# A change to a kernel

A Trainium2 kernel in Tile. Each change is traced through the code before it is run; then its result is given, and at the end why.

## The inputs

From the reference program:

~~~python
D_MODEL = 1024
BATCH = 1
SEQ = 256
DEPTH = 1
CHUNK = 64
Q_BLOCK = 128
MEM_LEN = 256
MEM_HEADS = 4
MEM_DIM = D_MODEL // MEM_HEADS
FOX_DIM = 64
FOX_W = D_MODEL // 4
FOX_HEADS = FOX_W // FOX_DIM
DIFF_QK_DIM = 32
DIFF_V_DIM = 2 * DIFF_QK_DIM
DIFF_W = D_MODEL // 4
DIFF_HEADS = DIFF_W // DIFF_V_DIM
HGRN_DIM = 128
HGRN_W = D_MODEL - FOX_W - DIFF_W
HGRN_HEADS = HGRN_W // HGRN_DIM
MIX_W = FOX_W + DIFF_W + HGRN_W
IN_SIZES = (FOX_W, FOX_W, FOX_W, FOX_HEADS, DIFF_W, DIFF_W, DIFF_W, HGRN_W, HGRN_W, HGRN_W, HGRN_W)
IN_W = sum(IN_SIZES)
N_EXPERTS = 16
N_GROUPS = 4
EXPERTS_PER_GROUP = N_EXPERTS // N_GROUPS
TOP_K = 2
EXPERT_FF = D_MODEL // 2
ALPHA = (2 * DEPTH) ** 0.25
BETA = (8 * DEPTH) ** -0.25
LN_EPS = 1e-5
kernel_name = 'hybrid_fox_diff_hgrn2_moe_encoder'
_drawn_inputs = setup_inputs
def setup_inputs(seed: int = 0) -> dict:
    key = jax.random.key(seed)
    ks = jax.random.split(key, 26)
    f32 = jnp.float32
    def nrm(k, shape, scale):
        return jax.random.normal(k, shape, f32) * scale
    d = D_MODEL
    return {
        'x': nrm(ks[0], (BATCH, SEQ, d), 1.0),
        'mem': nrm(ks[1], (BATCH, MEM_LEN, d), 1.0),
        'ln_in_g': 1.0 + nrm(ks[2], (d,), 0.02),
        'ln_in_b': nrm(ks[3], (d,), 0.02),
        'w_in': nrm(ks[4], (DEPTH, d, IN_W), d ** -0.5),
        'fox_fb': jax.random.uniform(ks[5], (DEPTH, FOX_HEADS), f32, 1.0, 3.0),
        'lam_q1': nrm(ks[6], (DEPTH, DIFF_QK_DIM), 0.1),
        'lam_k1': nrm(ks[7], (DEPTH, DIFF_QK_DIM), 0.1),
        'lam_q2': nrm(ks[8], (DEPTH, DIFF_QK_DIM), 0.1),
        'lam_k2': nrm(ks[9], (DEPTH, DIFF_QK_DIM), 0.1),
        'diff_norm_g': 1.0 + nrm(ks[10], (DEPTH, DIFF_V_DIM), 0.02),
        'hgrn_lb': nrm(ks[11], (DEPTH, HGRN_W), 0.1),
        'hgrn_norm_g': 1.0 + nrm(ks[12], (DEPTH, HGRN_DIM), 0.02),
        'w_out': nrm(ks[13], (DEPTH, MIX_W, d), BETA * MIX_W ** -0.5),
        'mem_wq': nrm(ks[14], (DEPTH, d, d), d ** -0.5),
        'mem_wk': nrm(ks[15], (DEPTH, d, d), d ** -0.5),
        'mem_wv': nrm(ks[16], (DEPTH, d, d), d ** -0.5),
        'mem_wo': nrm(ks[17], (DEPTH, d, d), BETA * d ** -0.5),
        'router_w': nrm(ks[18], (d, N_EXPERTS), d ** -0.5),
        'router_b': nrm(ks[19], (N_EXPERTS,), 0.01),
        'w1': nrm(ks[20], (DEPTH, N_EXPERTS, d, EXPERT_FF), d ** -0.5),
        'w3': nrm(ks[21], (DEPTH, N_EXPERTS, d, EXPERT_FF), d ** -0.5),
        'w2': nrm(ks[22], (DEPTH, N_EXPERTS, EXPERT_FF, d), BETA * EXPERT_FF ** -0.5),
        'ln_g': 1.0 + nrm(ks[23], (DEPTH, 3, d), 0.02),
        'ln_b': nrm(ks[24], (DEPTH, 3, d), 0.02),
    }
def setup_inputs(seed=0):
    import zlib
    import numpy as np
    out = dict(_drawn_inputs(seed))
    spreads = {}
    factors = {'lam_q1': 2.692,
     'lam_k1': 2.687,
     'lam_k2': 8.0,
     'diff_norm_g': 3.487,
     'hgrn_norm_g': 3.507}
    for name, (base, spread) in spreads.items():
        noise = np.random.default_rng([zlib.crc32(name.encode()), seed]).standard_normal(out[name].shape)
        drawn = base * np.exp(spread * noise) if base else spread * noise
        out[name] = jnp.asarray(drawn.astype(out[name].dtype))
    for name, factor in factors.items():
        out[name] = (out[name] * factor).astype(out[name].dtype)
    return out
~~~

## The kernel

This version passes the check below. Parts that the changes do not touch are left out, as marked.

~~~python
import math
from contextlib import ExitStack
import concourse.bass as bass
import concourse.tile as tile
from concourse import mybir
from concourse.masks import make_identity
from concourse._compat import with_exitstack
F32 = mybir.dt.float32
F32R = mybir.dt.float32r
BF = mybir.dt.bfloat16
I32 = mybir.dt.int32
AF = mybir.ActivationFunctionType
OP = mybir.AluOpType
AX = mybir.AxisListType
PSUM = bass.MemoryType.PSUM
P = 128
T = 256
D = 1024
KT = 8
NE = 16
FF = 512
CAP = 64
ALPHA = 2.0 ** 0.25
IALPHA = 1.0 / ALPHA
EPS = 1e-5
LAM_INIT = 0.2
NEG = -1e30
SLOT = 8 * 260
@with_exitstack
def encoder_kernel(
    ctx: ExitStack,
    tc: tile.TileContext,
    x, mem, ln_in_g, ln_in_b, w_in, fox_fb, lam_q1, lam_k1, lam_q2, lam_k2,
# ... lines 34 to 37 left out
):
    nc = tc.nc
    V, S, G, TE = nc.vector, nc.scalar, nc.gpsimd, nc.tensor
    def tap(name, ap):
        if dbg is not None and name in dbg:
            nc.sync.dma_start(dbg[name], ap)
    x, mem, w_in, w_out = x[0], mem[0], w_in[0], w_out[0]
    mem_wq, mem_wk, mem_wv, mem_wo = mem_wq[0], mem_wk[0], mem_wv[0], mem_wo[0]
    w1, w3, w2 = w1[0], w3[0], w2[0]
    out = out[0]
    const = ctx.enter_context(tc.tile_pool(name="const", bufs=1))
    small = ctx.enter_context(tc.tile_pool(name="small", bufs=4))
    keep = ctx.enter_context(tc.tile_pool(name="keep", bufs=1))
    ringa = ctx.enter_context(tc.tile_pool(name="ringa", bufs=1))
    p1 = ctx.enter_context(tc.tile_pool(name="p1", bufs=4, space=PSUM))
    p2 = ctx.enter_context(tc.tile_pool(name="p2", bufs=2, space=PSUM))
    ws = ctx.enter_context(tc.tile_pool(name="ws", bufs=1))
    xa_ctx = ExitStack()
    xa = xa_ctx.enter_context(tc.tile_pool(name="xa", bufs=1))
    mix_ctx = ExitStack()
    mix = mix_ctx.enter_context(tc.tile_pool(name="mix", bufs=1, side="right"))
    NA, NB_, NC_ = 3, 5, 5
    cnt = [0]
    class Ring:
        def __init__(self, slots):
            self.slots, self.pos = slots, 0
        def next(self):
            pool, tag = self.slots[self.pos % len(self.slots)]
            self.pos += 1
            cnt[0] += 1
            return pool.tile([P, SLOT], F32, tag=tag, name=f"w_{cnt[0]}")
    ring = Ring([(ringa, f"wa{i}") for i in range(NA)])
    def t8(dt=F32):
        cnt[0] += 1
        return xa.tile([P, KT, T], dt, tag="t8", name=f"t8_{cnt[0]}", bufs=6)
    def sm(shape, name, dt=F32):
        cnt[0] += 1
        return small.tile(shape, dt, tag=f"sm_{'_'.join(map(str, shape))}_{dt}", name=f"{name}_{cnt[0]}")
    def ps1(name):
        cnt[0] += 1
        return p1.tile([P, 512], F32, tag="p1", name=f"{name}_{cnt[0]}")
    def ps2(name):
        cnt[0] += 1
        return p2.tile([P, 1024], F32, tag="p2", name=f"{name}_{cnt[0]}")
    xz = keep.tile([P, 2, D], F32, tag="xz", name="xz")
    for tb in range(2):
        nc.sync.dma_start(xz[:, tb, :], x[tb * P:(tb + 1) * P, :])
    vecs = const.tile([66, P], F32, tag="vecs", name="vecs")
    S.dma_start(vecs[0:8, :], ln_in_g.rearrange("(a p) -> a p", p=P))
    S.dma_start(vecs[8:16, :], ln_in_b.rearrange("(a p) -> a p", p=P))
    S.dma_start(vecs[16:40, :], ln_g[0].rearrange("l (a p) -> (l a) p", p=P))
    S.dma_start(vecs[40:64, :], ln_b[0].rearrange("l (a p) -> (l a) p", p=P))
    S.dma_start(vecs[64:65, :], hgrn_norm_g)
    S.dma_start(vecs[65:66, 0:64], diff_norm_g)
    S.dma_start(vecs[65:66, 64:128], diff_norm_g)
    def load_w(src, c0, n):
        t = ring.next()
        nc.sync.dma_start(
            t[:, :KT * n].rearrange("p (k n) -> p k n", k=KT),
            src[:, c0:c0 + n].rearrange("(k p) n -> p k n", p=P),
        )
        return t, n
    S.preload_act_table_set("natural_log_exp_and_others")
    ident = const.tile([P, P], F32, tag="ident", name="ident")
    make_identity(nc, ident)
    identb = const.tile([P, P], BF, tag="identb", name="identb")
    make_identity(nc, identb)
    epsc = const.tile([P, 2], F32, tag="epsc", name="epsc")
    G.memset(epsc[:, 0:1], EPS)
    G.memset(epsc[:, 1:2], EPS * IALPHA * IALPHA)
    rowU = mix.tile([P, 2, P], F32, tag="rowU", name="rowU")
    G.memset(rowU, 1.0)
    G.affine_select(out=rowU[:, 0, :], in_=rowU[:, 0, :], compare_op=OP.is_ge, fill=0.0,
                    base=0, pattern=[[1, P]], channel_multiplier=-1)
    rowG = mix.tile([P, 2, P], F32, tag="rowG", name="rowG")
# ... lines 113 to 115 left out
    foxm = mix.tile([P, 2, 2, P], BF, tag="foxm", name="foxm")
# ... lines 117 to 120 left out
    dfm = mix.tile([P, 3, P], BF, tag="dfm", name="dfm")
# ... lines 122 to 124 left out
    LEVELS = [128, 64, 32, 16, 8, 4, 2]
    lmask = {}
    for B in LEVELS:
        h = B // 2
        m = mix.tile([P, P // B, B], BF, tag=f"lm{B}", name=f"lm{B}")
# ... lines 130 to 136 left out
    ones_seg = mix.tile([P, 8, 64], BF, tag="ones_seg", name="ones_seg")
    G.memset(ones_seg, 1.0)
    G.memset(ones_seg[:, :, 0:1], 0.0)
    strict = const.tile([P, 2, P], BF, tag="strict", name="strict")
# ... lines 141 to 143 left out
    iota1 = const.tile([P, CAP], F32, tag="iota1", name="iota1")
    G.iota(iota1, pattern=[[1, CAP]], base=1, channel_multiplier=0,
           allow_small_or_imprecise_dtypes=True)
    tiew = const.tile([P, 4], F32, tag="tiew", name="tiew")
    G.iota(tiew, pattern=[[-1, 4]], base=4, channel_multiplier=0,
           allow_small_or_imprecise_dtypes=True)
    iota16 = const.tile([P, NE], F32, tag="iota16", name="iota16")
    G.iota(iota16, pattern=[[1, NE]], base=0, channel_multiplier=0,
           allow_small_or_imprecise_dtypes=True)
    rw = const.tile([P, KT, 32], F32, tag="rw", name="rw")
    G.memset(rw, 0.0)
    G.dma_start(rw[:, :, 0:NE], router_w.rearrange("(k p) e -> p k e", p=P))
    rb = const.tile([P, NE], F32, tag="rb", name="rb")
    G.dma_start(rb, router_b.unsqueeze(0).to_broadcast([P, NE]))
    fb = const.tile([P, 4], F32, tag="fb", name="fb")
    G.dma_start(fb, fox_fb.to_broadcast([P, 4]))
    lamv = const.tile([P, 4, 32], F32, tag="lamv", name="lamv")
    for i, a in enumerate((lam_q1, lam_k1, lam_q2, lam_k2)):
        G.dma_start(lamv[:, i, :], a.to_broadcast([P, 32]))
    vc = const.tile([P, 66], F32, tag="vc", name="vc")
    vps = ps1("vps")
    TE.transpose(vps[:, :66], vecs, ident[:66, :66])
    V.tensor_copy(vc, vps[:, :66])
    dg8 = const.tile([P, 1], F32, tag="dg8", name="dg8")
    V.tensor_scalar_mul(dg8, vc[:, 65:66], 1.0 - LAM_INIT)
    def gcol(ln, kt):
        return vc[:, kt:kt + 1] if ln < 0 else vc[:, 16 + 8 * ln + kt:17 + 8 * ln + kt]
    def bcol(ln, kt):
        return vc[:, 8 + kt:9 + kt] if ln < 0 else vc[:, 40 + 8 * ln + kt:41 + 8 * ln + kt]
    def bcast_rows(ln, gb):
        for i in range(2):
            src = (ln_in_g, ln_in_b)[i].unsqueeze(0) if ln < 0 else (ln_g, ln_b)[i][0, ln:ln + 1, :]
            row = keep.tile([1, D], F32, tag="row", name=f"row{ln}_{i}")
            G.dma_start(row, src)
            G.partition_broadcast(gb[:, i, :], row)
        return gb
    def rsqrt(dst, v, eps_ap, eps, n):
        l = sm([P, n], "rs_l")
        S.activation(l, v, AF.Ln, bias=eps_ap)
        S.activation(dst, l, AF.Exp, scale=-0.5)
        a = sm([P, n], "rs_a")
        V.scalar_tensor_tensor(a, v, eps, dst, op0=OP.add, op1=OP.mult)
        V.tensor_mul(a, a, dst)
        V.tensor_scalar(a, a, -0.5, 1.5, op0=OP.mult, op1=OP.add)
        V.tensor_mul(dst, dst, a)
    def ln_norm(z, eps_i, eps, chunk=512):
        n = D // chunk
        st = sm([P, n, 6], "st")
        for c in range(n):
            V.bn_stats(st[:, c, :], z[:, c * chunk:(c + 1) * chunk])
        mv = sm([P, 2], "mv")
        V.bn_aggr(mv, st)
        r = sm([P, 1], "rstd")
        rsqrt(r, mv[:, 1:2], epsc[:, eps_i:eps_i + 1], eps, 1)
        V.tensor_scalar(z, z, mv[:, 0:1], r, op0=OP.subtract, op1=OP.mult)
    def do_split(full, a, k0, k1, c0, c1):
        hi, lo = a
        S.copy(hi[:, k0:k1, c0:c1], full)
        V.tensor_sub(lo[:, k0:k1, c0:c1], full, hi[:, k0:k1, c0:c1].bitcast(F32))
    def to_T(src, ln, a, tb, full=None, raw=False):
        c0, c1 = tb * P, (tb + 1) * P
        for half in range(2):
            k0, k1 = half * 4, half * 4 + 4
            ps = ps1("tr")
            for kt in range(k0, k1):
                TE.transpose(ps[:, (kt - k0) * P:(kt - k0 + 1) * P], src[:, kt * P:(kt + 1) * P], ident)
            if full is None:
                cnt[0] += 1
                f = ws.tile([P, 4, P], F32, tag="tf", name=f"tf_{cnt[0]}", bufs=2)
            else:
                f = full[:, k0:k1, c0:c1]
            if raw:
                i = ps.rearrange("p (k t) -> p k t", k=4)
                if half == 0:
                    S.copy(f, i)
                else:
                    V.tensor_copy(f, i)
            else:
                for kt in range(k0, k1):
                    if half == 0:
                        S.activation(f[:, kt - k0, :], ps[:, (kt - k0) * P:(kt - k0 + 1) * P], AF.Identity,
                                     scale=gcol(ln, kt), bias=bcol(ln, kt))
                    else:
                        V.tensor_scalar(f[:, kt - k0, :], ps[:, (kt - k0) * P:(kt - k0 + 1) * P],
                                        gcol(ln, kt), bcol(ln, kt), op0=OP.mult, op1=OP.add)
            if a is not None:
                do_split(f, a, k0, k1, c0, c1)
    def split_w(wt):
        t, n = wt
        cnt[0] += 1
        wh = ws.tile([P, SLOT], F32R, tag="wh", name=f"wh_{cnt[0]}", bufs=2)
        wl = ws.tile([P, SLOT], F32R, tag="wl", name=f"wl_{cnt[0]}", bufs=2)
        for half in range(2):
            sl = slice(half * 4 * n, (half + 1) * 4 * n)
            S.copy(wh[:, sl], t[:, sl])
            V.tensor_sub(wl[:, sl], t[:, sl], wh[:, sl].bitcast(F32))
        return tuple(a[:, :KT * n].rearrange("p (k n) -> p k n", k=KT) for a in (wh, wl))
    def proj_a(o, w, cb, a):
        wh, wl = w
        ah, al = a
        c = slice(cb * P, (cb + 1) * P)
        for kt in range(KT):
            TE.matmul(o, wh[:, kt, c], ah[:, kt, :], start=(kt == 0), stop=False)
            TE.matmul(o, wh[:, kt, c], al[:, kt, :], start=False, stop=False)
        for kt in range(KT):
            TE.matmul(o, wl[:, kt, c], ah[:, kt, :], start=False, stop=(kt == KT - 1))
    def proj_b(o, w, tb, a, order=range(KT)):
        wh, wl = w
        ah, al = a
        c = slice(tb * P, (tb + 1) * P)
        order = list(order)
        for kt in order:
            TE.matmul(o, ah[:, kt, c], wh[:, kt, :], start=(kt == order[0]), stop=False)
            TE.matmul(o, al[:, kt, c], wh[:, kt, :], start=False, stop=False)
        for kt in order:
            TE.matmul(o, ah[:, kt, c], wl[:, kt, :], start=False, stop=(kt == order[-1]))
    LOGEXP, SILU = "natural_log_exp_and_others", "silu_and_others"
    def preload(name):
        tc.keep_in_program_order(S.preload_act_table_set(name))
    def pair():
        return t8(F32R), t8(F32R)
    def act(dt=F32R):
        cnt[0] += 1
        return ws.tile([P, KT, T], dt, tag="act", name=f"act_{cnt[0]}", bufs=2)
    jobs = []
    n_load, n_split = [0], [0]
    def add_job(src, c0, n, fn):
        jobs.append([src, c0, n, fn, None])
    def ahead(loads, splits):
        while n_load[0] < min(loads, len(jobs)):
            j = jobs[n_load[0]]
            j[4] = load_w(*j[:3])
            n_load[0] += 1
        while n_split[0] < min(splits, len(jobs)):
            j = jobs[n_split[0]]
            j[4] = split_w(j[4])
            n_split[0] += 1
    done = [0]
    def run(n=1):
        for _ in range(n):
            i = done[0]
            ahead(i + 4, i + 2)
            jobs[i][3](jobs[i][4])
            done[0] += 1
    def rows2(t):
        return t.rearrange("p k t -> p (k t)").rearrange("p (b c) -> p b c", b=2)
    def job_a(dst, a, evac):
        def fn(w):
            ps = ps1("pa")
            for cb in range(2):
                proj_a(ps[:, cb * T:(cb + 1) * T], w, cb, a)
            evac(dst, ps.rearrange("p (a t) -> p a t", a=2))
        return fn
    def job_b(dst, a, evac):
        def fn(w):
            ps = ps1("pb")
            for tb in range(2):
                proj_b(ps[:, tb * 256:(tb + 1) * 256], w, tb, a)
            evac(dst, ps.rearrange("p (a t) -> p a t", a=2))
        return fn
    def silu(dst, src):
        S.activation(dst, src, AF.Silu)
# ... lines 306 to 310 left out
    hc = mix.tile([P, 4, T], F32, tag="hc", name="hc")
# ... lines 312 to 314 left out
    fq = mix.tile([P, 2, T], F32, tag="fq", name="fq")
    fk = mix.tile([P, 2, T], F32, tag="fk", name="fk")
    fv = mix.tile([P, 2, 256], F32, tag="fv", name="fv")
    dq = mix.tile([P, 2, T], F32, tag="dq", name="dq")
    dk = mix.tile([P, 2, T], F32, tag="dk", name="dk")
    dv = mix.tile([P, 2, 256], F32, tag="dv", name="dv")
    lf = sm([P, 2, 4], "lf")
    def w6(name, dt=F32):
        cnt[0] += 1
        return mix.tile([P, 1536], dt, tag="w6", name=f"{name}_{cnt[0]}", bufs=4)
# ... lines 325 to 346 left out
    def job_fv(w):
        for tb in range(2):
            ps = ps1("fv")
            proj_b(ps[:, :260], w, tb, hT)
            V.tensor_copy(fv[:, tb, :], ps[:, :256])
            V.tensor_add(lf[:, tb, :], ps[:, 256:260], fb)
        fe = sm([P, 2, 4], "fe")
        S.activation(fe, lf, AF.Abs)
        S.activation(fe, fe, AF.Exp, scale=-1.0)
        S.activation(fe, fe, AF.Ln, bias=1.0)
        V.scalar_tensor_tensor(lf, lf, 0.0, fe, op0=OP.min, op1=OP.subtract)
    mv_holder = []
    def job_mv(i):
        def fn(w):
            if not mv_holder:
                mv_holder.append(rows2(t8()))
            job_b(mv_holder[0][:, :, 256 * i:256 * i + 256], memT, V.tensor_copy)(w)
        return fn
    def job_mk(i):
        return job_a(kT[:, 2 * i:2 * i + 2, :], memT, S.copy)
# ... lines 367 to 382 left out
    def res_jobs(wsrc, a, order):
        zp = []
        def half(i, tb, w):
            if not zp:
                zp.extend([ps2("z0"), ps2("z1")])
            c = slice(256 * i, 256 * i + 256)
            proj_b(zp[tb][:, c], w, tb, a, order)
            V.scalar_tensor_tensor(xz[:, tb, c], zp[tb][:, c], IALPHA, h[:, tb, c],
                                   op0=OP.mult, op1=OP.add)
        hold = []
        def job(i):
            def fn(w):
                if i < 2:
                    half(i, 0, w)
                    half(i, 1, w)
                elif i == 2:
                    half(2, 0, w)
                    hold.append(w)
                else:
                    half(3, 0, w)
                    half(2, 1, hold[0])
                    half(3, 1, w)
# ... lines 405 to 409 left out
    yTs, h1T, at, qT = [], [], [], []
# ... lines 411 to 414 left out
    def job_mq(i):
        def fn(w):
            if not qT:
                qT.append(t8())
            job_a(qT[0][:, 2 * i:2 * i + 2, :], h1T, S.copy)(w)
        return fn
# ... lines 421 to 423 left out
    h = keep.tile([P, 2, D], F32, tag="h", name="h")
    mt = rows2(t8())
    for tb in range(2):
        nc.sync.dma_start(mt[:, tb, :], mem[tb * P:(tb + 1) * P, :])
    ahead(2, 0)
    for tb in range(2):
        to_T(mt[:, tb, :], 0, memT, tb, raw=True)
    ahead(3, 1)
    gb = bcast_rows(-1, rows2(t8()))
    for tb in range(2):
# ... lines 434 to 436 left out
    for tb in range(2):
# ... lines 438 to 442 left out
    A = hA[:, :1024].rearrange("p (n t) -> p n t", n=8)
    A01 = hA[:, 1024:1536].rearrange("p (n t) -> p n t", n=4)
    G.memset(hA[:, :1024], 0.0)
    def bc(ap, n):
        return ap.to_broadcast(list(ap.shape[:-1]) + [n])
    def apply_level(Sps, mask):
        V.copy_predicated(A, mask.bitcast(mybir.dt.int16).unsqueeze(1).to_broadcast([P, 8, P]),
                          Sps.rearrange("p (n t) -> p n t", n=8))
    def level_x(B):
        X = w6(f"X{B}")[:, :1024]
# ... lines 453 to 478 left out
    def hgrn_diag():
        sp = ps2("Sd")
        kf, qf = (a.rearrange("p a t -> p (a t)") for a in (hk, hq))
        for n in range(8):
            c = slice(n * P, (n + 1) * P)
            TE.matmul(sp[:, c], kf[:, c], qf[:, c], start=True, stop=True)
        apply_level(sp, identb)
    def hgrn_256():
        X = level_x(256)
        sp1 = ps1("S256")
        for n in range(4):
            TE.matmul(sp1[:, n * P:(n + 1) * P], X[:, n * T:n * T + P], X[:, n * T + P:(n + 1) * T],
                      start=True, stop=True)
        S.copy(A01, sp1.rearrange("p (n t) -> p n t", n=4))
    def hgrn_level(B):
        X = level_x(B)
        sp = ps2(f"S{B}")
        for n in range(8):
            c = slice(n * P, (n + 1) * P)
            TE.matmul(sp[:, c], X[:, c], X[:, c], start=True, stop=True)
        apply_level(sp, lmask[B])
    def hgrn_out(tb):
# ... lines 501 to 519 left out
        for n in range(4):
            TE.transpose(pt[:, n * P:(n + 1) * P], yo[:, n * P:(n + 1) * P], ident)
        V.tensor_scalar(yT[:, 4:8, tb * P:(tb + 1) * P], pt.rearrange("p (n t) -> p n t", n=4),
                        vc[:, 64:65], None, op0=OP.mult)
    def softmax_rows(ps_view, dst_view, nh, scale, name):
        mx = sm([P, nh], name + "mx")
        V.reduce_max(mx, ps_view, axis=AX.X)
        nm = sm([P, nh], name + "nm")
        V.tensor_scalar_mul(nm, mx, -scale)
        se = sm([P, nh], name + "se")
        for i in range(nh):
            S.activation(dst_view[:, i], ps_view[:, i], AF.Exp, scale=scale,
                         bias=nm[:, i:i + 1], accum_out=se[:, i:i + 1])
        r = sm([P, nh], name + "r")
        V.reciprocal(r, se)
        return r
    fox = {}
    def fox_bias():
        L = w6("L").rearrange("p (h a t) -> p h a t", h=4, a=3)
        for hd in range(4):
            G.tensor_scalar(L[:, hd, 0:2, :], rowU, lf[:, 0, hd:hd + 1], None, op0=OP.mult)
            G.tensor_scalar(L[:, hd, 2, :], rowU[:, 0, :], lf[:, 1, hd:hd + 1], None, op0=OP.mult)
        fox["L"] = L
        PT = w6("PT")
        fox["PT0"] = PT[:, :1024].rearrange("p (h t) -> p h t", h=4)
        fox["PT1"] = PT[:, 1024:1536].rearrange("p (h t) -> p h t", h=4)
    def fox_block(tb):
        L, PT0, PT1 = fox["L"], fox["PT0"], fox["PT1"]
        ns = P * (tb + 1)
        psl = ps2("fl")
        tq = slice(tb * P, (tb + 1) * P)
        banks = [psl[:, par * 512:par * 512 + 2 * ns] for par in range(2)]
        for par in range(2):
            bv = banks[par]
            mrhs = foxm[:, :, 1, :] if tb == 0 else foxm.rearrange("p a b t -> p (a b t)")
            TE.matmul(bv if tb else bv.rearrange("p (a t) -> p a t", a=2), identb, mrhs,
                      start=True, stop=False)
        for pr in range(2):
            for par in range(2):
                rows = slice(64 * par, 64 * par + 64)
                TE.matmul(banks[par][:, pr * ns:(pr + 1) * ns], fq[rows, pr, tq], fk[rows, pr, :ns],
                          start=False, stop=False)
# ... lines 562 to 576 left out
        V.reduce_max(mx, psv, axis=AX.X)
# ... lines 578 to 586 left out
        for hh in range(4):
            V.tensor_scalar(pv[:, hh, :], pv[:, hh, :], r[:, hh:hh + 1], None, op0=OP.mult)
        for sb in range(tb + 1):
            pt = ps1("fpt")
            for hh in range(4):
                TE.transpose(pt[:, hh * P:(hh + 1) * P], pv[:, hh, sb * P:(sb + 1) * P], ident)
            ptv = pt.rearrange("p (h t) -> p h t", h=4)
            if sb == 0:
# ... lines 595 to 597 left out
    def fox_out():
        PT0, PT1 = fox["PT0"], fox["PT1"]
        for pr in range(2):
            py = ps1("fy")
            for par in range(2):
                hd, hh = 2 * pr + par, 2 * par + pr
                o = py[64 * par:64 * par + 64, :T]
                TE.matmul(o, fv[:, 0, hd * 64:(hd + 1) * 64], PT0[:, hh, :], start=True, stop=False)
                TE.matmul(o[:, P:T], fv[:, 1, hd * 64:(hd + 1) * 64], PT1[:, hh, :],
                          start=False, stop=True)
            V.tensor_copy(yT[:, pr, :], py[:, :T])
    DSC = 32 ** -0.5
    dst = {}
    def diff_prep():
        lp = sm([P, 2, 32], "lp")
        V.tensor_mul(lp[:, 0, :], lamv[:, 0, :], lamv[:, 1, :])
        V.tensor_mul(lp[:, 1, :], lamv[:, 2, :], lamv[:, 3, :])
        ls = sm([P, 2], "ls")
        V.reduce_sum(ls, lp, axis=AX.X)
        S.activation(ls, ls, AF.Exp)
        lam = sm([P, 1], "lam")
        V.scalar_tensor_tensor(lam, ls[:, 0:1], LAM_INIT, ls[:, 1:2], op0=OP.add, op1=OP.subtract)
        dst["lam"] = lam
    def diff_head(hd):
        lam = dst["lam"]
        j, hj = hd // 2, hd % 2
        psl = ps2("dl")
        for m in range(2):
            TE.matmul(psl[:, m * 512:m * 512 + 384], identb, dfm.rearrange("p a t -> p (a t)"),
                      start=True, stop=False)
        for m in range(2):
            i = 2 * hj + m
            rows = slice(32 * i, 32 * i + 32)
            bv = psl[:, m * 512:m * 512 + 384]
            TE.matmul(bv[:, 0:128], dq[rows, j, 0:128], dk[rows, j, 0:128],
                      start=False, stop=False, tile_position=(32 * i, 0))
            TE.matmul(bv[:, 128:384], dq[rows, j, 128:256], dk[rows, j, :],
                      start=False, stop=True, tile_position=(32 * i, 0))
        e = w6("de")[:, :768].rearrange("p (m c) -> p m c", m=2)
        psv = psl.rearrange("p (m c) -> p m c", m=2)
        rr = []
        for tb in range(2):
            c = slice(0, 128) if tb == 0 else slice(128, 384)
            rr.append(softmax_rows(psv[:, :, c], e[:, :, c], 2, DSC, f"d{tb}"))
        for tb in range(2):
            c = slice(0, 128) if tb == 0 else slice(128, 384)
            r2 = sm([P, 1], "r2")
            V.tensor_mul(r2, rr[tb][:, 1:2], lam)
            V.tensor_scalar(e[:, 1, c], e[:, 1, c], r2, None, op0=OP.mult)
            V.scalar_tensor_tensor(e[:, 0, c], e[:, 0, c], rr[tb][:, 0:1], e[:, 1, c],
                                   op0=OP.mult, op1=OP.subtract)
        dT = w6("dT")[:, :384]
        pt = ps1("dpt")
        for q, c0 in enumerate((0, 128, 256)):
            TE.transpose(pt[:, q * P:(q + 1) * P], e[:, 0, c0:c0 + P], ident)
        S.copy(dT, pt[:, :384])
        dyp = ps1("dy")
        rows = slice(64 * hj, 64 * hj + 64)
        o = dyp[rows, :T]
        TE.matmul(o, dv[:, 0, hd * 64:(hd + 1) * 64], dT[:, 0:256], start=True, stop=False)
        TE.matmul(o[:, P:T], dv[:, 1, hd * 64:(hd + 1) * 64], dT[:, 256:384],
                  start=False, stop=True)
        if hj == 0:
            dst[j] = w6("dy")
        S.copy(dst[j][rows, :T], o)
    def diff_norm(j):
        sq = dst[j]
        y, s2 = sq[:, :T], sq[:, 1024:1024 + T]
        V.tensor_mul(s2, y, y)
        pm = ps1("dms")
        TE.matmul(pm[:, :T], blk1, s2, start=True, stop=True)
        ms, rs, a = sq[:, 256:512], sq[:, 512:768], sq[:, 768:1024]
        V.tensor_scalar_add(ms, pm[:, :T], EPS)
# ... lines 671 to 673 left out
        V.tensor_mul(a, a, rs)
        V.tensor_scalar(a, a, -0.5, 1.5, op0=OP.mult, op1=OP.add)
        V.tensor_mul(rs, rs, a)
        V.scalar_tensor_tensor(yT[:, 2 + j, :], y, dg8, rs, op0=OP.mult, op1=OP.mult)
    blk1 = mix.tile([P, P], F32, tag="blk1", name="blk1")
    G.memset(blk1, 0.0)
    for i in range(2):
        G.memset(blk1[64 * i:64 * i + 64, 64 * i:64 * i + 64], 1.0 / 64)
    def split_y(k0):
        if not yTs:
            yTs.extend((act(), act()))
        do_split(yT[:, k0:k0 + 2, :], yTs, k0, k0 + 2, 0, T)
    hgrn_256()
# ... lines 687 to 715 left out
    split_y(0)
    run()
    diff_head(2)
    diff_norm(0)
    run()
    diff_head(3)
    run()
    diff_norm(1)
    split_y(2)
    tap("yT", yT)
    mix_ctx.close()
    rb_pool = ctx.enter_context(tc.tile_pool(name="ringb", bufs=1, side="right"))
    ering = Ring([(rb_pool, f"wb{i}") for i in range(NB_)])
    def load_chunk(e, i):
        t = ering.next()[:, :2048]
        if i < 4:
            tv = t.rearrange("p (k n) -> p k n", k=4)
            nc.sync.dma_start(tv, (w1, w3)[i // 2][e, 512 * (i % 2):512 * (i % 2) + 512, :].rearrange(
                "(k p) n -> p k n", p=P))
        else:
            tv = t.rearrange("p (k n) -> p k n", k=2)
            nc.sync.dma_start(tv, w2[e, 256 * (i - 4):256 * (i - 4) + 256, :].rearrange(
                "(k p) n -> p k n", p=P))
        return tv
    echunks = []
    for pr in range(NE // 2):
        echunks += [(2 * pr + ee, i) for ee in range(2) for i in range(4)]
        echunks += [(2 * pr + ee, 4 + i) for i in range(2) for ee in range(2)]
    n_chunk = [0]
    experts = [[[None] * 6 for _ in range(2)] for _ in range(NE // 2)]
    def expert_chunks(n):
        for _ in range(min(n, len(echunks) - n_chunk[0])):
            e, i = echunks[n_chunk[0]]
            experts[e // 2][e % 2][i] = load_chunk(e, i)
            n_chunk[0] += 1
    def expert_ahead(pr):
        expert_chunks(12 * (pr + 1) - n_chunk[0])
    EPSA = EPS * IALPHA * IALPHA
    def residual(ln, t):
        gb = bcast_rows(ln, rows2(t))
        for tb in range(2):
            G.tensor_mul(h[:, tb, :], xz[:, tb, :], gb[:, 0, :])
            G.tensor_add(h[:, tb, :], h[:, tb, :], gb[:, 1, :])
    run(4)
    h1T.extend((act(), act()))
    for tb in range(2):
        ln_norm(xz[:, tb, :], 1, EPSA)
# ... lines 763 to 770 left out
    PmT = t8().rearrange("p k t -> p (k t)").rearrange("p (b s h t) -> p b s h t", b=2, s=2, h=4)
    at.extend((act(), act()))
    for tb in range(2):
        tq = slice(tb * P, (tb + 1) * P)
        psl = ps2("ml")
        for hd in range(4):
            for kk in range(2):
# ... lines 778 to 781 left out
        for hd in range(4):
            V.tensor_scalar(pv[:, hd, :], pv[:, hd, :], r[:, hd:hd + 1], None, op0=OP.mult)
        for sb in range(2):
            pt = ps1("mpt")
            for hd in range(4):
                TE.transpose(pt[:, hd * P:(hd + 1) * P], pv[:, hd, sb * P:(sb + 1) * P], ident)
            if sb == 0:
                S.copy(PmT[:, tb, sb], pt.rearrange("p (h t) -> p h t", h=4))
            else:
                V.tensor_copy(PmT[:, tb, sb], pt.rearrange("p (h t) -> p h t", h=4))
        for g in range(2):
            pa = ps1("ma")
            for dd in range(4):
                d = 4 * g + dd
                for sb in range(2):
                    TE.matmul(pa[:, dd * P:(dd + 1) * P], mv[:, sb, d * P:(d + 1) * P],
                              PmT[:, tb, sb, d // 2, :], start=(sb == 0), stop=(sb == 1))
            cnt[0] += 1
            f = ws.tile([P, 4, P], F32, tag="tf", name=f"tf_{cnt[0]}", bufs=2)
            if g == 0:
                S.copy(f, pa.rearrange("p (k t) -> p k t", k=4))
            else:
                V.tensor_copy(f, pa.rearrange("p (k t) -> p k t", k=4))
            do_split(f, at, 4 * g, 4 * g + 4, tb * P, (tb + 1) * P)
    xa_ctx.close()
    rc_pool = ctx.enter_context(tc.tile_pool(name="ringc", bufs=1, reuse_waits="tile"))
    ering.slots += [(rc_pool, f"wc{i}") for i in range(NC_)]
    ahead(len(jobs), 0)
    expert_chunks(NC_)
    run(4)
    ering.slots += ring.slots
    expert_chunks(NA)
    n2 = xz
    h2T = act(F32)
    biased = sm([P, 2, NE], "biased")
    scores = sm([P, 2, NE], "scores")
    lg = ps1("lg")
    for tb in range(2):
        ln_norm(xz[:, tb, :], 1, EPSA)
        to_T(xz[:, tb, :], 1, None, tb, full=h2T)
        rp = ps1("rp")
        for g in range(4):
            for k2 in range(2):
                kt = 2 * g + k2
                TE.matmul(rp[32 * g:32 * g + 32, :P], rw[:, kt, :], h2T[:, kt, tb * P:(tb + 1) * P],
                          start=(k2 == 0), stop=(k2 == 1), tile_position=(0, 32 * g))
        rs = ws.tile([P, 4, P], F32, tag="tf", name=f"rs_{tb}", bufs=2)[:, 0, :]
        V.tensor_copy(rs, rp[:, :P])
        TE.transpose(lg[:, tb * P:(tb + 1) * P], rs, ident)
        z = sm([P, NE], "z")
        V.reduce_sum(z, lg[:, tb * P:(tb + 1) * P].rearrange("p (g e) -> p e g", g=4)[:, :NE, :],
# ... lines 833 to 836 left out
        V.tensor_add(biased[:, tb, :], scores[:, tb, :], rb)
    residual(1, act(F32))
    tap("h2", h)
    tap("scores", scores)
# ... lines 841 to 850 left out
    V.tensor_tensor(t1, t1, t2, op=OP.max)
# ... lines 852 to 854 left out
    V.reduce_max(gm, gs, axis=AX.X)
    V.tensor_tensor(t1, gs, bc(gm.unsqueeze(2), 4), op=OP.is_ge)
    V.tensor_mul(t1, t1, tiew.unsqueeze(1).to_broadcast([P, 2, 4]))
    V.reduce_max(gm, t1, axis=AX.X)
    V.tensor_tensor(t2, t1, bc(gm.unsqueeze(2), 4), op=OP.is_equal)
    ing = sm([P, 2, 4], "ing")
    V.tensor_scalar(ing, t2, -NEG, NEG, op0=OP.mult, op1=OP.add)
    msk = sm([P, 2, NE], "msk")
    mskg = msk.rearrange("p b (g e) -> p b g e", g=4)
    V.tensor_tensor(mskg, bg, bc(t2.unsqueeze(3), 4), op=OP.mult)
    V.tensor_tensor(mskg, mskg, bc(ing.unsqueeze(3), 4), op=OP.add)
    sel = sm([P, 2, NE], "sel")
    gate = const.tile([P, 2, NE], F32, tag="gate", name="gate")
    oh = sm([P, 2, NE], "oh")
    for tb in range(2):
# ... lines 870 to 876 left out
        V.scalar_tensor_tensor(sel[:, tb, :], iota16, f8[:, 1:2], sel[:, tb, :],
                               op0=OP.is_equal, op1=OP.add)
    V.tensor_mul(oh, sel, scores)
    gsum = sm([P, 2], "gsum")
    V.reduce_sum(gsum, oh, axis=AX.X)
    V.reciprocal(gsum, gsum)
    V.tensor_tensor(gate, oh, bc(gsum.unsqueeze(2), NE), op=OP.mult)
    selb = sm([P, 2, NE], "selb", BF)
    V.tensor_copy(selb, sel)
    tap("gate", gate)
    pp = ps1("pos")
    TE.matmul(pp[:, 0:NE], strict[:, 0, :], selb[:, 0, :], start=True, stop=True)
    TE.matmul(pp[:, NE:2 * NE], strict[:, 1, :], selb[:, 0, :], start=True, stop=False)
    TE.matmul(pp[:, NE:2 * NE], strict[:, 0, :], selb[:, 1, :], start=False, stop=True)
    TE.matmul(pp[:, 2 * NE:3 * NE], strict[:, 1, :], selb[:, 0, :], start=True, stop=False)
    TE.matmul(pp[:, 2 * NE:3 * NE], strict[:, 1, :], selb[:, 1, :], start=False, stop=True)
    pos = const.tile([P, 2, NE], F32, tag="pos", name="pos")
    V.scalar_tensor_tensor(pos, pp[:, :2 * NE].rearrange("p (b e) -> p b e", b=2), 1.0, sel,
                           op0=OP.add, op1=OP.mult)
    cmax = sm([P, 1], "cmax")
    V.reduce_max(cmax, pp[:, 2 * NE:3 * NE], axis=AX.X)
    cmaxi = const.tile([P, 1], I32, tag="cmaxi", name="cmaxi")
    V.tensor_copy(cmaxi, cmax)
    preload(SILU)
    def mt_tile(shape, tag, name):
        cnt[0] += 1
        return ws.tile(shape, F32, tag=tag, name=f"{name}_{cnt[0]}", bufs=2)
    def gather(pr):
        pk = mt_tile([P, 7, 256], "act", "pk")
        poh, pgd = (pk[:, i].rearrange("p (b e c) -> p b e c", b=2, e=2) for i in range(2))
        es = slice(2 * pr, 2 * pr + 2)
        V.tensor_tensor(poh, iota1.unsqueeze(1).unsqueeze(1).to_broadcast([P, 2, 2, CAP]),
                        bc(pos[:, :, es].unsqueeze(3), CAP), op=OP.is_equal)
        G.tensor_tensor(pgd, poh, bc(gate[:, :, es].unsqueeze(3), CAP), op=OP.mult)
        xgT = mt_tile([P, KT, P], "wh", "xgT")
        for half in range(2):
            xg = ps1("xg")
            for k in range(4):
                kt = 4 * half + k
                o = xg[:, k * P:(k + 1) * P]
                for tb in range(2):
                    TE.matmul(o, n2[:, tb, kt * P:(kt + 1) * P],
                              poh[:, tb].rearrange("p e c -> p (e c)"), start=(tb == 0), stop=(tb == 1))
            for k in range(4):
                kt = 4 * half + k
                if half == 0:
                    S.activation(xgT[:, kt, :], xg[:, k * P:(k + 1) * P], AF.Identity,
                                 scale=gcol(1, kt), bias=bcol(1, kt))
                else:
                    V.tensor_scalar(xgT[:, kt, :], xg[:, k * P:(k + 1) * P],
                                    gcol(1, kt), bcol(1, kt), op0=OP.mult, op1=OP.add)
        gt_ps = ps1("gt")
        for tb in range(2):
            TE.transpose(gt_ps[:, tb * P:(tb + 1) * P],
                         pgd[:, tb].rearrange("p e c -> p (e c)"), ident)
        pgT = pk[:, 2].rearrange("p (b t) -> p b t", b=2)
        V.tensor_copy(pgT, gt_ps[:, :2 * P].rearrange("p (b t) -> p b t", b=2))
        return xgT, pgT, pk
    def stage1(xgT, pk, ee, we):
        hp = []
        for wi in range(2):
            hps = ps1(f"h{wi}")
            for kt in range(KT):
                for half in range(2):
                    TE.matmul(hps[64 * half:64 * half + 64, :256], xgT[:, kt, ee * CAP:(ee + 1) * CAP],
                              we[2 * wi + kt // 4][:, kt % 4, half * 256:half * 256 + 256],
                              start=(kt == 0), stop=(kt == KT - 1))
            hp.append(hps)
        hid = pk[:, 3 + 2 * ee]
        S.activation(hid, hp[0][:, :256], AF.Silu)
        V.tensor_mul(hid, hid, hp[1][:, :256])
        hps = ps1("hidT")
        for c in range(2):
            TE.transpose(hps[:, c * P:(c + 1) * P], hid[:, c * P:(c + 1) * P], ident)
        hidT = pk[:, 4 + 2 * ee].rearrange("p (c f s) -> p c f s", c=2, f=2)
        S.copy(hidT, hps[:, :2 * P].rearrange("p (c f s) -> p c f s", c=2, f=2))
        return hidT
    def stage2(hidTs, wss, pgT):
        yp = [ps1("y"), ps1("y")]
        for kt in range(4):
            for half in range(2):
                c = slice(half * 512, half * 512 + 512)
                for ee in range(2):
                    TE.matmul(yp[half][64 * ee:64 * ee + 64, :], hidTs[ee][:, kt % 2, kt // 2, :],
                              wss[ee][4 + kt // 2][:, kt % 2, c], start=(kt == 0), stop=(kt == 3))
        ysb = mt_tile([P, D], "wl", "ysb")
        S.copy(ysb[:, :512], yp[0])
        V.tensor_copy(ysb[:, 512:], yp[1])
        for tb in range(2):
            cp = ps2("cp")
            for half in range(2):
                c = slice(half * 512, half * 512 + 512)
                TE.matmul(cp[:, c], pgT[:, tb, :], ysb[:, c], start=True, stop=True)
            V.scalar_tensor_tensor(h[:, tb, :], cp, IALPHA, h[:, tb, :], op0=OP.mult, op1=OP.add)
    g = gather(0)
    for pr in range(NE // 2):
        expert_ahead(pr + 1)
        wss = experts[pr]
        hidTs = [stage1(g[0], g[2], ee, wss[ee]) for ee in range(2)]
        pgT = g[1]
        if pr + 1 < NE // 2:
            g = gather(pr + 1)
        stage2(hidTs, wss, pgT)
    gslot = ering.slots[ering.pos % len(ering.slots)]
    gb = ering.next()[:, :2 * D].rearrange("p (a d) -> p a d", a=2)
    ering.slots.remove(gslot)
    ering.pos = 0
    bcast_rows(2, gb)
    rv = nc.values_load(cmaxi[0:1, 0:1], min_val=0, max_val=T)
    with tc.If(rv > CAP):
        hxs = [mt_tile([P, KT, P], "wh", "xgT") for _ in range(2)]
        for tb in range(2):
            ps = ps2("otr")
            for kt in range(KT):
                TE.transpose(ps[:, kt * P:(kt + 1) * P], n2[:, tb, kt * P:(kt + 1) * P], ident)
            for kt in range(KT):
                V.tensor_scalar(hxs[tb][:, kt, :], ps[:, kt * P:(kt + 1) * P],
                                gcol(1, kt), bcol(1, kt), op0=OP.mult, op1=OP.add)
        go = sm([P, 2, NE], "go")
        V.tensor_scalar(go, pos, float(CAP), None, op0=OP.is_gt)
        V.tensor_mul(go, go, gate)
        V.tensor_scalar_mul(go, go, IALPHA)
        for e in range(NE):
            we = [load_chunk(e, i) for i in range(6)]
            for tb in range(2):
                hp = []
                for wi in range(2):
                    hps = ps1(f"oh{wi}")
                    for kt in range(KT):
                        TE.matmul(hps, hxs[tb][:, kt, :], we[2 * wi + kt // 4][:, kt % 4, :],
                                  start=(kt == 0), stop=(kt == KT - 1))
                    hp.append(hps)
                hid = mt_tile([P, D], "wl", "ysb")
                S.activation(hid[:, :FF], hp[0], AF.Silu)
                V.tensor_mul(hid[:, :FF], hid[:, :FF], hp[1])
                tp = ps1("ohT")
                for c in range(4):
                    TE.transpose(tp[:, c * P:(c + 1) * P], hid[:, c * P:(c + 1) * P], ident)
                hT4 = hid[:, FF:]
                V.tensor_copy(hT4, tp)
                yp = ps2("oy")
                for half in range(2):
                    for kt in range(4):
                        TE.matmul(yp[:, half * 512:half * 512 + 512], hT4[:, kt * P:(kt + 1) * P],
                                  we[4 + kt // 2][:, kt % 2, half * 512:half * 512 + 512],
                                  start=(kt == 0), stop=(kt == 3))
                V.scalar_tensor_tensor(h[:, tb, :], yp, go[:, tb, e:e + 1], h[:, tb, :],
                                       op0=OP.mult, op1=OP.add)
    preload(LOGEXP)
    for tb in range(2):
        z = h[:, tb, :]
        ln_norm(z, 1, EPSA)
        V.tensor_mul(z, z, gb[:, 0, :])
        V.tensor_add(z, z, gb[:, 1, :])
        nc.sync.dma_start(out[tb * P:(tb + 1) * P, :], z)
_INS = ['x', 'mem', 'ln_in_g', 'ln_in_b', 'w_in', 'fox_fb', 'lam_q1', 'lam_k1', 'lam_q2', 'lam_k2',
        'diff_norm_g', 'hgrn_norm_g', 'w_out', 'mem_wq', 'mem_wk', 'mem_wv', 'mem_wo',
        'router_w', 'router_b', 'w1', 'w3', 'w2', 'ln_g', 'ln_b']
_OUTS = [((1, 256, 1024), 'float32')]
def kernel(**inputs):
# ... lines 1037 to 1043 left out
    for name in _INS:
        a = _np.ascontiguousarray(inputs[name])
        arrays[f"in_{name}_dram"] = a
        args.append(nc.dram_tensor(f"in_{name}_dram", a.shape, _mybir.dt.from_np(a.dtype), kind="ExternalInput").ap())
    for i, (shape, dtype) in enumerate(_OUTS):
        dt = _mybir.dt.from_np(_np.dtype(dtype))
        args.append(nc.dram_tensor(f"out_{i}_dram", shape, dt, kind="ExternalOutput").ap())
    with _tile.TileContext(nc) as tc:
        encoder_kernel(tc, *args)
    r = _run(nc, [arrays], core_ids=[0])
    got = tuple(r.results[0][f"out_{i}_dram"] for i in range(len(_OUTS)))
    return got[0]
~~~

## The check

Each version is built for the chip and then run in the instruction-level simulator with its race detector on. The run must end, and the outputs must be finite and agree with the reference within bounds. A version can fail by a data race, a semaphore race, a deadlock, NaN or inf, wrong values, a read of memory that it has not written, or a refusal by the build. The simulator fills memory that was never written with NaN and refuses most reads of bytes that still belong to an earlier tile. Tile gives a tile its slot at its first write; tiles of one tag take their slots in the order in which the code first writes them, while other ready work may be reordered; a deadlock over slots is found when the kernel is built.

## Change 1, to the kernel above

~~~diff
--- before.py
+++ after.py
@@ -49,24 +49,26 @@
     small = ctx.enter_context(tc.tile_pool(name="small", bufs=4))
     keep = ctx.enter_context(tc.tile_pool(name="keep", bufs=1))
     ringa = ctx.enter_context(tc.tile_pool(name="ringa", bufs=1))
-    p1 = ctx.enter_context(tc.tile_pool(name="p1", bufs=4, space=PSUM))
-    p2 = ctx.enter_context(tc.tile_pool(name="p2", bufs=2, space=PSUM))
+    ps_ctx = ExitStack()
+    p1 = ps_ctx.enter_context(tc.tile_pool(name="p1", bufs=4, space=PSUM))
+    p2 = ps_ctx.enter_context(tc.tile_pool(name="p2", bufs=2, space=PSUM))
+    pools = [p1]
     ws = ctx.enter_context(tc.tile_pool(name="ws", bufs=1))
     xa_ctx = ExitStack()
     xa = xa_ctx.enter_context(tc.tile_pool(name="xa", bufs=1))
     mix_ctx = ExitStack()
     mix = mix_ctx.enter_context(tc.tile_pool(name="mix", bufs=1, side="right"))
-    NA, NB_, NC_ = 3, 5, 5
+    NA, NB_, NC_ = 3, 5, 6
     cnt = [0]
     class Ring:
         def __init__(self, slots):
             self.slots, self.pos = slots, 0
-        def next(self):
-            pool, tag = self.slots[self.pos % len(self.slots)]
+        def next(self, n=SLOT):
+            pool, tag, bufs = self.slots[self.pos % len(self.slots)]
             self.pos += 1
             cnt[0] += 1
-            return pool.tile([P, SLOT], F32, tag=tag, name=f"w_{cnt[0]}")
-    ring = Ring([(ringa, f"wa{i}") for i in range(NA)])
+            return pool.tile([P, n], F32, tag=tag, name=f"w_{cnt[0]}", bufs=bufs)
+    ring = Ring([(ringa, f"wa{i}", 1) for i in range(NA)])
     def t8(dt=F32):
         cnt[0] += 1
         return xa.tile([P, KT, T], dt, tag="t8", name=f"t8_{cnt[0]}", bufs=6)
@@ -75,7 +77,7 @@
         return small.tile(shape, dt, tag=f"sm_{'_'.join(map(str, shape))}_{dt}", name=f"{name}_{cnt[0]}")
     def ps1(name):
         cnt[0] += 1
-        return p1.tile([P, 512], F32, tag="p1", name=f"{name}_{cnt[0]}")
+        return pools[0].tile([P, 512], F32, tag="p1", name=f"{name}_{cnt[0]}")
     def ps2(name):
         cnt[0] += 1
         return p2.tile([P, 1024], F32, tag="p2", name=f"{name}_{cnt[0]}")
@@ -725,9 +727,9 @@
     tap("yT", yT)
     mix_ctx.close()
     rb_pool = ctx.enter_context(tc.tile_pool(name="ringb", bufs=1, side="right"))
-    ering = Ring([(rb_pool, f"wb{i}") for i in range(NB_)])
+    ering = Ring([(rb_pool, f"wb{i}", 1) for i in range(NB_)])
     def load_chunk(e, i):
-        t = ering.next()[:, :2048]
+        t = ering.next(2048)
         if i < 4:
             tv = t.rearrange("p (k n) -> p k n", k=4)
             nc.sync.dma_start(tv, (w1, w3)[i // 2][e, 512 * (i % 2):512 * (i % 2) + 512, :].rearrange(
@@ -805,12 +807,12 @@
             do_split(f, at, 4 * g, 4 * g + 4, tb * P, (tb + 1) * P)
     xa_ctx.close()
     rc_pool = ctx.enter_context(tc.tile_pool(name="ringc", bufs=1, reuse_waits="tile"))
-    ering.slots += [(rc_pool, f"wc{i}") for i in range(NC_)]
+    ering.slots += [(rc_pool, f"wc{i}", 1) for i in range(NC_)]
     ahead(len(jobs), 0)
     expert_chunks(NC_)
     run(4)
-    ering.slots += ring.slots
-    expert_chunks(NA)
+    ering.slots += ring.slots + [(ws, "wl", 2)] * 2
+    expert_chunks(NA + 2)
     n2 = xz
     h2T = act(F32)
     biased = sm([P, 2, NE], "biased")
@@ -897,6 +899,8 @@
     V.reduce_max(cmax, pp[:, 2 * NE:3 * NE], axis=AX.X)
     cmaxi = const.tile([P, 1], I32, tag="cmaxi", name="cmaxi")
     V.tensor_copy(cmaxi, cmax)
+    ps_ctx.close()
+    pools[0] = ctx.enter_context(tc.tile_pool(name="p8", bufs=8, space=PSUM, reuse_waits="tile"))
     preload(SILU)
     def mt_tile(shape, tag, name):
         cnt[0] += 1
@@ -908,7 +912,8 @@
         V.tensor_tensor(poh, iota1.unsqueeze(1).unsqueeze(1).to_broadcast([P, 2, 2, CAP]),
                         bc(pos[:, :, es].unsqueeze(3), CAP), op=OP.is_equal)
         G.tensor_tensor(pgd, poh, bc(gate[:, :, es].unsqueeze(3), CAP), op=OP.mult)
-        xgT = mt_tile([P, KT, P], "wh", "xgT")
+        xy = mt_tile([P, 2, D], "wh", "xy")
+        xgT = xy[:, 0, :].rearrange("p (k t) -> p k t", k=KT)
         for half in range(2):
             xg = ps1("xg")
             for k in range(4):
@@ -931,7 +936,7 @@
                          pgd[:, tb].rearrange("p e c -> p (e c)"), ident)
         pgT = pk[:, 2].rearrange("p (b t) -> p b t", b=2)
         V.tensor_copy(pgT, gt_ps[:, :2 * P].rearrange("p (b t) -> p b t", b=2))
-        return xgT, pgT, pk
+        return xgT, pgT, pk, xy[:, 1, :]
     def stage1(xgT, pk, ee, we):
         hp = []
         for wi in range(2):
@@ -951,7 +956,7 @@
         hidT = pk[:, 4 + 2 * ee].rearrange("p (c f s) -> p c f s", c=2, f=2)
         S.copy(hidT, hps[:, :2 * P].rearrange("p (c f s) -> p c f s", c=2, f=2))
         return hidT
-    def stage2(hidTs, wss, pgT):
+    def stage2(hidTs, wss, pgT, ysb):
         yp = [ps1("y"), ps1("y")]
         for kt in range(4):
             for half in range(2):
@@ -959,38 +964,36 @@
                 for ee in range(2):
                     TE.matmul(yp[half][64 * ee:64 * ee + 64, :], hidTs[ee][:, kt % 2, kt // 2, :],
                               wss[ee][4 + kt // 2][:, kt % 2, c], start=(kt == 0), stop=(kt == 3))
-        ysb = mt_tile([P, D], "wl", "ysb")
         S.copy(ysb[:, :512], yp[0])
         V.tensor_copy(ysb[:, 512:], yp[1])
         for tb in range(2):
-            cp = ps2("cp")
             for half in range(2):
                 c = slice(half * 512, half * 512 + 512)
-                TE.matmul(cp[:, c], pgT[:, tb, :], ysb[:, c], start=True, stop=True)
-            V.scalar_tensor_tensor(h[:, tb, :], cp, IALPHA, h[:, tb, :], op0=OP.mult, op1=OP.add)
+                cp = ps1("cp")
+                TE.matmul(cp, pgT[:, tb, :], ysb[:, c], start=True, stop=True)
+                V.scalar_tensor_tensor(h[:, tb, c], cp, IALPHA, h[:, tb, c], op0=OP.mult, op1=OP.add)
     g = gather(0)
     for pr in range(NE // 2):
         expert_ahead(pr + 1)
         wss = experts[pr]
         hidTs = [stage1(g[0], g[2], ee, wss[ee]) for ee in range(2)]
-        pgT = g[1]
+        pgT, ysb = g[1], g[3]
         if pr + 1 < NE // 2:
             g = gather(pr + 1)
-        stage2(hidTs, wss, pgT)
+        stage2(hidTs, wss, pgT, ysb)
     gslot = ering.slots[ering.pos % len(ering.slots)]
-    gb = ering.next()[:, :2 * D].rearrange("p (a d) -> p a d", a=2)
-    ering.slots.remove(gslot)
-    ering.pos = 0
+    gb = ering.next(2 * D).rearrange("p (a d) -> p a d", a=2)
+    assert gslot[2] == 1
+    ering.slots = [x for x in ering.slots if x[2] == 1 and x != gslot]
     bcast_rows(2, gb)
     rv = nc.values_load(cmaxi[0:1, 0:1], min_val=0, max_val=T)
     with tc.If(rv > CAP):
-        hxs = [mt_tile([P, KT, P], "wh", "xgT") for _ in range(2)]
+        hxs = [mt_tile([P, KT, P], "wh", "hx") for _ in range(2)]
         for tb in range(2):
-            ps = ps2("otr")
             for kt in range(KT):
-                TE.transpose(ps[:, kt * P:(kt + 1) * P], n2[:, tb, kt * P:(kt + 1) * P], ident)
-            for kt in range(KT):
-                V.tensor_scalar(hxs[tb][:, kt, :], ps[:, kt * P:(kt + 1) * P],
+                ps = ps1("otr")
+                TE.transpose(ps[:, :P], n2[:, tb, kt * P:(kt + 1) * P], ident)
+                V.tensor_scalar(hxs[tb][:, kt, :], ps[:, :P],
                                 gcol(1, kt), bcol(1, kt), op0=OP.mult, op1=OP.add)
         go = sm([P, 2, NE], "go")
         V.tensor_scalar(go, pos, float(CAP), None, op0=OP.is_gt)
@@ -1006,7 +1009,7 @@
                         TE.matmul(hps, hxs[tb][:, kt, :], we[2 * wi + kt // 4][:, kt % 4, :],
                                   start=(kt == 0), stop=(kt == KT - 1))
                     hp.append(hps)
-                hid = mt_tile([P, D], "wl", "ysb")
+                hid = mt_tile([P, D], "act", "hid")
                 S.activation(hid[:, :FF], hp[0], AF.Silu)
                 V.tensor_mul(hid[:, :FF], hid[:, :FF], hp[1])
                 tp = ps1("ohT")
@@ -1014,14 +1017,14 @@
                     TE.transpose(tp[:, c * P:(c + 1) * P], hid[:, c * P:(c + 1) * P], ident)
                 hT4 = hid[:, FF:]
                 V.tensor_copy(hT4, tp)
-                yp = ps2("oy")
                 for half in range(2):
+                    c = slice(half * 512, half * 512 + 512)
+                    yp = ps1("oy")
                     for kt in range(4):
-                        TE.matmul(yp[:, half * 512:half * 512 + 512], hT4[:, kt * P:(kt + 1) * P],
-                                  we[4 + kt // 2][:, kt % 2, half * 512:half * 512 + 512],
+                        TE.matmul(yp, hT4[:, kt * P:(kt + 1) * P], we[4 + kt // 2][:, kt % 2, c],
                                   start=(kt == 0), stop=(kt == 3))
-                V.scalar_tensor_tensor(h[:, tb, :], yp, go[:, tb, e:e + 1], h[:, tb, :],
-                                       op0=OP.mult, op1=OP.add)
+                    V.scalar_tensor_tensor(h[:, tb, c], yp, go[:, tb, e:e + 1], h[:, tb, c],
+                                           op0=OP.mult, op1=OP.add)
     preload(LOGEXP)
     for tb in range(2):
         z = h[:, tb, :]
~~~

### Trace

1. The diff in order.
   - `ps_ctx` now owns p1 (4 banks) and p2 (2 × 2 banks), and `pools = [p1]` redirects `ps1`.
   - `NC_` goes from 5 to 6.
   - Ring slots become `(pool, tag, bufs)`, and `next(n=SLOT)` takes a width.
   - `load_chunk` asks for 2048 columns.
   - `ering.slots` gains wa0..2 plus `(ws, "wl", 2)` twice, and `expert_chunks(NA + 2)` follows.
   - After `cmaxi`, the PSUM pools close and p8 (8 bufs) opens.
   - `gather` makes `xy` `[P, 2, D]` under "wh": row 0 is xgT, row 1 is ysb.
   - `stage2` takes ysb and uses a one-bank `cp` per half.
   - The tail drops gslot and the wl entries from the slots, with no `ering.pos = 0`.
   - The overflow branch uses `ps1` and puts hid under "act".

2. PSUM capacity and names. A `[P, 512]` F32 tile is 2048 B, one bank. p1 and p2 take 4 + 4 = 8 banks, and p8 takes 8 after they close. Does any later line still call `ps2` or hold a p1 tile? The last old tile is `pp`, read by `pos` and by `V.reduce_max(cmax, ...)`, both above `ps_ctx.close()`. Below it, `cp`, `otr` and `oy` all became `ps1`, which reads `pools[0]` at call time. No call to `ps2` remains there.

3. Could p8 touch a bank before its old reader ends? The new pool has `reuse_waits="tile"`, the option already on `ringc`, which also takes over a closed pool's bytes. The old tiles' accesses are all traced before the close, so Tile has their accessors to order against. The language's automatic dependencies cover the handover; nothing printed switches them off.

4. Live PSUM tiles. `gather` holds one xg at a time, then gt. `stage1` holds h0, h1, then hidT. `stage2` holds two y tiles, then cp tiles. In the branch: oh0, oh1, ohT, oy. Each tile's reader follows directly and none needs a tile eight places later, so rotation over 8 cannot form a cycle.

5. Accumulation bits. Each `cp` matmul has `start=True, stop=True` on its own bank. `oy` opens at kt = 0 and closes at kt = 3 within one bank. The y tiles have two groups, partitions 0–63 and 64–127. Per the Trainium skill's PSUM page, a first matmul clears the bank only in the 32-partition quadrants it writes, so ee = 1 leaves ee = 0's partial sums alone. This holds as before.

6. Operands. `V.scalar_tensor_tensor(h[:, tb, c], cp, IALPHA, h[:, tb, c], ...)` has one PSUM and one SBUF tensor, each `[P, 512]`. The PSUM page allows VectorE one PSUM tensor input. In the branch, `yp` with the scalar `go[:, tb, e:e + 1]` is the same form. `otr` writes and reads columns 0..127 only. Legal.

7. Ring arithmetic. `pos` rises once per `load_chunk`, so chunk c has pos = c. No chunk call before `xa_ctx.close()` is printed; with none there, pos starts at 0 after it. Then pos 0..5 over 11 slots gives wb0..4 and wc0; pos 6..10 over 16 gives wc1..5. `expert_ahead(1)` loads 24 − 11 = 13 more: pos 11..23 on wa0..2, wl twice, wb0..4, wc0..2.

8. Can the FIFO of loads on sync deadlock? First trip: chunk 16 takes chunk 0's slot, read by `stage1` of pair 0, whose chunks 0..7 are already queued ahead. Chunk 23 takes chunk 7's. Middle, `expert_ahead(2)`: chunks 24..35. Chunk 24 replaces chunk 8, read in `stage2(0)`, which needs chunks 8..11. Chunks 30 and 31 need the wl bufs of chunks 14 and 15, which are pair 1, expert 0, i = 2 and 3; their `stage1` needs chunks 12..15. Last: chunk 95 replaces chunk 79, pair 6, index 7. A consumer of chunk c − 16 needs loads at most about c − 13, always ahead in the queue. The cycle does not exist.

9. Tag "wl". Earlier holders are `split_w` tiles. The final four jobs run in `run(4)`, before `ering.slots += ring.slots + [(ws, "wl", 2)] * 2`. No later `split_w` is printed, ysb moved out, and hid moved to "act". A 2048-column tile fits the 2080-column slot. So first writes of wl after that point are chunk loads alone, in ring order.

10. Tag "wh". `xy` is 2 × 1024 = 2048 columns, within SLOT. During iteration pr, `g = gather(pr + 1)` precedes `stage2(hidTs, wss, pgT, ysb)`, so xy(pr) and xy(pr+1) coexist in two bufs. xy(pr+2) is first written in iteration pr + 1, after `stage2(pr)` in the code, so its slot comes free. `pgT, ysb = g[1], g[3]` is taken before g is rebound, so the right ysb is kept.

11. Is ysb written before it is read? `S.copy(ysb[:, :512], yp[0])` and `V.tensor_copy(ysb[:, 512:], yp[1])` cover all 1024 columns before the `cp` matmuls. xgT rows come from `gather`, 8 × 128 columns. No unwritten bytes are read.

12. Tail slots. After 96 chunks pos = 96, and 96 % 16 = 0, so gslot is wb0 with bufs 1: the assert passes. gb is 2 × 1024 columns, the full tile, written by `partition_broadcast`. The filter leaves 16 − 2 − 1 = 13 slots. pos is then 97, 97 % 13 = 6: expert 0 of the branch uses indices 6..11, expert 1 uses 12, 0..4, expert 2 uses 5..10. Six live tiles never collide with each other or with gb. The missing reset only shifts the start.

13. Branch tags. Two hx tiles fill "wh" after xy(6) and xy(7) end. hid takes "act" after pk(6) and pk(7); its width 1024 fits. Each hid is last read by its `oy` matmuls, and two bufs suffice.

14. Space. wc now totals 6 × 8192 = 49152 B. The printed xa content is six t8 tiles of 8 × 256 × 4 = 8192 B, also 49152 B, opened last on that side, so ringc ends no higher than xa did. ringb is 5 × 8192 = 40960 B; mix holds at least w6 at 24576, hc 4096 and six 2048 B tiles, 40960 B before its masks. The pair fits where xa and mix fitted together.

15. Could the sixth wc load stall? `ahead(len(jobs), 0)` queues the remaining job weights ahead of `expert_chunks(NC_)`, so the wc loads wait for the t8 readers, already traced. `run(4)` needs no sync load behind them.

16. Weighing. No fault follows from the printed lines. The riskiest access is the chunk load into "wl", closed by `run(4)` standing before the slot extension and by ysb moving to `xy[:, 1, :]`. The PSUM pool handover is second, ordered by the traced tile accesses. The forecast is that the version passes, with the left-out lines and the pool swap as the remaining doubt.

Verdict before the run: it passes the check (chance of passing: 86 in 100).

### Result

The version passed the check.

## Why change 1 passed

A near version deadlocked:

~~~text
DeadlockException: Deadlock detected!
Tile w_609_4706 (needed by I-4707, InstDMACopy from kernel.py::735) is waiting for a slot of tag 'wa1' of pool 'ringa' (bufs=1); all of that tag's slots are held by w_606_4700.
Tile w_610_4708 (needed by I-4709, InstDMACopy from kernel.py::739) is waiting for a slot of tag 'wa2' of pool 'ringa' (bufs=1); all of that tag's slots are held by w_607_4702.
Tile w_611_4710 (needed by I-4711, InstDMACopy from kernel.py::739) is waiting for a slot of tag 'wa0' of pool 'ringa' (bufs=1); all of that tag's slots are held by w_608_4704.
If the tiles on a line above must be live at the same time, raise bufs= for their tag or give some of them another tag.
[cut]
~~~

From that version to this one:

~~~diff
--- before.py
+++ after.py
@@ -982,6 +982,8 @@
             g = gather(pr + 1)
         stage2(hidTs, wss, pgT, ysb)
+    gslot = ering.slots[ering.pos % len(ering.slots)]
     gb = ering.next(2 * D).rearrange("p (a d) -> p a d", a=2)
-    ering.slots = ring.slots
+    assert gslot[2] == 1
+    ering.slots = [x for x in ering.slots if x[2] == 1 and x != gslot]
     bcast_rows(2, gb)
     rv = nc.values_load(cmaxi[0:1, 0:1], min_val=0, max_val=T)
~~~

The branch can break most easily at the weight slots left for `we = [load_chunk(e, i) for i in range(6)]`. All six tiles stay live across `for tb in range(2)`: `tb = 1` reads the `w1` tiles again, after `tb = 0` has used the second `w3` half and both `w2` tiles.

The line that keeps this right is `ering.slots = [x for x in ering.slots if x[2] == 1 and x != gslot]`. Of 16 entries it drops two "wl" and gslot, leaving 13 distinct one-buffer slots, so six consecutive loads never share one, and gb's slot is not reused.

The near version had `ering.slots = ring.slots`, three slots. With `pos` 97 after gb, 97 % 3 = 1, so an expert's first three loads take wa1, wa2, wa0. That matches w_606, w_607 and w_608 in the message. The next three, w_609 to w_611, one from the `w1`/`w3` load and two from the `w2` load, wait for those slots, while their holders cannot be released before matmuls that need the waiting tiles.

The rule is in the message: tiles live together need as many slots. The starting kernel was protected by `ering.slots.remove(gslot)`, which left 12 of 13.

On a chip. No chip run of this version is shown, and a pass in the simulator leaves that open.

The trace in hindsight. The forecast was right. Step 12 decided it: 96 chunks, gslot wb0, 13 slots left, start at 97 % 13 = 6, and six live tiles on indices 6..11, then 12, 0..4, then 5..10. The recount agrees, and the near version's first slot, wa1, fits `pos` 97. Step 7 rested on left-out lines holding no chunk load before `xa_ctx.close()`, and step 3 on an assumption about how a pool hands over PSUM banks. The pass settles, for the build and simulator only, the space doubt of step 14 and the bank handover of step 3.

To carry over. When a change re-forms the slot list of a rotating weight ring, count the tiles that one later consumer holds live together, here six across two passes, and check that at least that many distinct slots remain after every removal.
